# A change to a kernel

A Trainium2 kernel in raw Bass. Each change is traced through the code before it is run; then its result is given, and at the end why.

## The inputs

From the reference program:

~~~python
D_MODEL = 1024
BATCH = 1
SEQ = 512
DEPTH = 2
HEAD_DIM = 64
H_A = 8
KV_RANK = 128
H_IDX = 8
D_IDX = 64
TOPK_MAX = 256
H_B = 8
Q_BLOCK = 128
N_BUCKETS = 32
T5_MAX_DIST = 128
G_C = 8
CHUNK = 128
C_WIDTH = G_C * HEAD_DIM
G_D = 8
D_WIDTH = G_D * HEAD_DIM
CONV_W = 3
D_FF = 2816
N_EVEN = (DEPTH + 1) // 2
N_ODD = DEPTH // 2
ALPHA = (2.0 * DEPTH) ** 0.25
BETA = (8.0 * DEPTH) ** -0.25
LN_EPS = 1e-5
EVEN_WIDTHS = (H_A * HEAD_DIM, KV_RANK, H_IDX * D_IDX, D_IDX, H_IDX,
               H_B * HEAD_DIM, H_B * HEAD_DIM, H_B * HEAD_DIM, H_B)
ODD_WIDTHS = (C_WIDTH, C_WIDTH, D_WIDTH, D_WIDTH, D_WIDTH)
EVEN_PROJ = sum(EVEN_WIDTHS)
ODD_PROJ = sum(ODD_WIDTHS)
EVEN_MIX = H_A * HEAD_DIM + H_B * HEAD_DIM
ODD_MIX = C_WIDTH + D_WIDTH
DEPTH_2 = 1
CTX_LEN = 256
GRID_W = 64
ATT_HEADS = 8
ATT_KV_HEADS = 2
ATT_GROUP = ATT_HEADS // ATT_KV_HEADS
ATT_HEAD_DIM = 64
ATT_WIDTH = ATT_HEADS * ATT_HEAD_DIM
ATT_KV_WIDTH = ATT_KV_HEADS * ATT_HEAD_DIM
ROPE_THETA = 10000.0
def setup_inputs(seed=0):
    out = dict(first_inputs(seed))
    for name, value in second_inputs(seed + 1).items():
        if name != "x":
            out[name + "_2"] = value
    return out
def setup_inputs(seed=0):
    import zlib
    import numpy as np
    out = dict(_drawn_inputs(seed))
    spreads = {}
    factors = {'rel_bias': 3.224,
     'od_sgu_g': 8.0,
     'od_sgu_b': 3.558,
     'ctx_2': 6.271,
     'c_ctx_2': 2.825,
     'b_mod_2': 2.71,
     'g_norm1_2': 8.0,
     'g_q_2': 8.0,
     'g_k_2': 8.0,
     'lb_raw_2': 8.0,
     'g_hg_2': 8.0,
     'g_norm2_2': 8.0,
     'g_final_2': 2.732}
    for name, (base, spread) in spreads.items():
        noise = np.random.default_rng([zlib.crc32(name.encode()), seed]).standard_normal(out[name].shape)
        drawn = base * np.exp(spread * noise) if base else spread * noise
        out[name] = __import__('jax').numpy.asarray(drawn.astype(out[name].dtype))
    for name, factor in factors.items():
        out[name] = (out[name] * factor).astype(out[name].dtype)
    return out
~~~

## The kernel

This version passes the check below. Parts that the changes do not touch are left out, as marked.

~~~python
import math
from contextlib import ExitStack
import concourse.bass as bass
import numpy as np
from concourse import mybir
F32 = mybir.dt.float32
F32R = mybir.dt.float32r
U8 = mybir.dt.uint8
ALU = mybir.AluOpType
ACT = mybir.ActivationFunctionType
AX = mybir.AxisListType
P = 128
D = 1024
KD = D // P
# ... lines 15 to 17 left out
HEADS, HD = 8, 64
D_IDX = 64
# ... lines 20 to 39 left out
RAW, SPLIT = 4, 2
CHUNK = 11 * P
class Weights:
    def __init__(self, signals, dram, kt, before):
        self.dram, self.n, self.kt, self.cols = dram, dram.shape[0], kt, kt * P
        self.before, self.next, self.order = before, None, None
        self.loaded, self.high, self.low, self.used = signals
        self.c0 = before.c0 + before.n if before else 0
        self.l0 = [before.l0[s] + len(range(s, before.n, RAW)) if before else 0 for s in range(RAW)]
        self.freed = [before.c0 + max(range(s, before.n, SPLIT)) + 1 if before else 0 for s in range(SPLIT)]
# ... lines 50 to 56 left out
def build(nc, A, out):
    with ExitStack() as ctx:
# ... lines 59 to 81 left out
        mean_of = keep("mean_of", [P, P])
# ... lines 83 to 88 left out
        bank = [psum[:, b * T:(b + 1) * T] for b in range(8)]
        signals = ([sem(f"w_loaded{s}") for s in range(RAW)], sem("w_high"), sem("w_low"), sem("w_used"))
        W, before = {}, None
        for name, kt in (("ev_in", KD), ("ev_out", KD), ("up0", KD), ("down0", NFF // 2),
                         ("od_in", KD), ("od_out", KD), ("up1", KD), ("down1", NFF // 2),
                         ("sb_in", KD), ("sb_out", KD), ("up2", KD), ("down2", NFF // 2)):
            W[name] = Weights(signals, A[name], kt, before)
            if before:
                before.next = W[name]
            before = W[name]
# ... lines 99 to 101 left out
        def prefetch(sp, w):
            for s in range(RAW):
                if w.before:
                    sp.wait_ge(w.low, w.before.c0 + max(range(s, w.before.n, RAW)) + 1)
# ... lines 106 to 115 left out
        def split_high(act, w, i, j):
# ... lines 117 to 120 left out
            elif w.before:
# ... lines 122 to 163 left out
        class Stage(Part):
# ... lines 165 to 224 left out
            def high(self, act, i, j, ahead):
                if ahead:
                    split_high(act, self.w, i, j + SPLIT)
                elif self.follow:
                    split_high(act, self.follow.w, 0, i * RAW + j + SPLIT - self.w.n)
            def low(self, dve, i, j, ahead):
                if ahead:
                    split_low(dve, self.w, i, j + SPLIT)
                elif self.follow:
# ... lines 234 to 248 left out
        at = ARENA
        hT, at = sb("ev_hT", [P, EV_N, T], at=at)
        near, at = sb("near_bias", [P, HEADS, 2 * P], at=at)
        far, at = sb("far_bias", [P, HEADS], at=at)
        w_uk, at = sb("w_uk", [P, 4, P], at=at)
        w_uv, at = sb("w_uv", [P, HEADS, HD], at=at)
        c_tm, at = sb("c_tm", [P, NB, P], at=at)
        v_tm, at = sb("v_tm", [P, NB, HEADS * HD], at=at)
        wtm, at = sb("wtm", [P, NB, HEADS], at=at)
        fq8, at = sb("fq8", [P, NB, HEADS], at=at)
        cumf, at = sb("cumf", [HEADS, T], at=at)
        causal, at = sb("causal", [P, P], at=at)
        ncum8, at = sb("ncum8", [P, HEADS, T], at=at)
        top8, at = sb("top8", [P, 8], at=at)
# ... lines 263 to 266 left out
        pTa, at = sb("pTa", [P, NB, 4, P], at=at)
        pTb, at = sb("pTb", [P, 2, NB, P], at=at)
        Xa_at = at
        Xa, at = sb("addend", [P, 3, T], at=at)
# ... lines 271 to 336 left out
        with nc.Block() as block:
# ... lines 338 to 365 left out
            def _(pool):
# ... lines 367 to 377 left out
                for u, (kind, i, h) in enumerate(units):
# ... lines 379 to 388 left out
                    else:
                        if h == 0 and i:
                            pool.wait_ge(a["mneg"], i)
                        elif h == 0:
# ... lines 393 to 402 left out
            def _(act):
# ... lines 404 to 413 left out
                act.dma_start(mean_of[:, :], A["mean_of"]).then_inc(s_par, 16)
# ... lines 415 to 417 left out
                def log_gates(part):
                    f = hT[0:HEADS, EV_MISC, :]
                    cf = A["place"]["b_f"]
                    if part == 0:
                        act.wait_ge(s_par, 48)
                        act.wait_ge(acc_free[0], ev.f0[0] + 2)
                        nc.scalar.activation(lf[:, 0, :], f, ACT.Abs, bias=cols[0:HEADS, cf:cf + 1]).then_inc(a["lsig"], 1)
                    elif part == 1:
                        act.wait_ge(a["lsig"], 1)
                        nc.scalar.activation(lf[:, 1, :], lf[:, 0, :], ACT.Exp, scale=-1.0).then_inc(a["lsig"], 1)
                    else:
                        act.wait_ge(a["lsig"], 2)
                        nc.scalar.activation(lf[:, 2, :], lf[:, 1, :], ACT.Ln, bias=1.0).then_inc(a["lsig"], 1)
                def relu(n):
# ... lines 432 to 436 left out
                    nc.scalar.activation(rbuf[:, n % 2, 0:n_w], bank[2 + n % 3][:, 0:n_w], ACT.Relu,
                                         scale=float(D_IDX) ** -0.5).then_inc(a["relu"], 1)
# ... lines 439 to 442 left out
                for c in range(GROUP_FROM):
# ... lines 444 to 461 left out
                    for h in spreads(c):
                        act.wait_ge(a["spread"], h + 1)
                        nc.scalar.activation(ncum8[:, h, :], bank[5][:, :], ACT.Copy, scale=-8.0).then_inc(a["spread_out"], 1)
# ... lines 465 to 467 left out
                def queries_out(i, half):
                    act.wait_ge(a["index"], row_queries(i, half))
                    nc.scalar.activation(qlT[:, i % 2, 4 * half:4 * half + 4, :], bank[6][:, :].rearrange("p (h q) -> p h q", h=4),
                                         ACT.Copy, scale=float(HD) ** -0.5).then_inc(a["relu"], 1)
# ... lines 472 to 487 left out
                def step(s):
                    if s < len(units):
# ... lines 490 to 492 left out
                        nc.scalar.activation(t, t, ACT.Exp, bias=stat[:, 0, s:s + 1], scale=-1.0,
# ... lines 494 to 532 left out
            def _(dve):
# ... lines 534 to 600 left out
                def step(s):
# ... lines 602 to 605 left out
                    if s < len(units):
# ... lines 607 to 612 left out
                        nc.vector.tensor_tensor_reduce(
                            out=tl[:, s % RING, 0:n], in0=logits_bank(s)[:, 0:n], in1=Xa[:, s % 3, 0:n],
                            scale=-1.0 if kind == "a" else -float(HD) ** -0.5, scalar=3.0e38, op0=ALU.add, op1=ALU.min,
# ... lines 616 to 622 left out
                    if s in o_b_low:
                        m, src, count = o_b_low[s]
                        dve.wait_ge(a["o_b_hi"], count)
# ... lines 626 to 650 left out
            def _(pe):
                w = W["ev_in"]
                def index(n):
# ... lines 654 to 656 left out
                    elif n == 0:
# ... lines 658 to 803 left out
        hidH, at = sb("hidH", [P, NFF, T], F32R, at=HID)
        hidL, at = sb("hidL", [P, NFF, T], F32R, at=at)
        scratch = at - 9 * T * 4
        sq, at_s = sb("sq", [P, 2, T], at=scratch)
        rstd, at_s = sb("rstd", [P, T], at=at_s)
        yt, at_s = sb("y", [P, 3, T], at=at_s)
        ht, at_s = sb("h", [P, 3, T], at=at_s)
        zsum, at = sb("zsum", [P, T], at=at)
        ab, at = sb("gate_value", [P, 2, T], at=at)
        hid, at = sb("hid", [P, T], at=at)
# ... lines 814 to 816 left out
        csil, at = sb("c_silu", [P, D], at=MOD)
        cctx, at = sb("cctx_silu", [P, D], at=at)
        mod_raw, at = sb("mod_raw", [P, 2, D], at=at)
        mod_part, at = sb("mod_part", [P, RAW, 2], at=at)
        mod_product = psum[:, 2 * T:2 * T + D]
        mod_in = [sem(f"mod_in{s}") for s in range(2)]
        c_in, c_silu, mod_used, mod_kept, mod_evac = map(sem, ("c_in", "c_silu", "mod_used", "mod_kept", "mod_evac"))
        mod_tiles = modT[:, :, :].rearrange("p (i j) v -> p i j v", j=RAW)
        class Modulation:
            rest, both = mod_n - mod_ctx, mod_ctx
            loops = (mod_n - mod_ctx) // RAW
            def load(self, pool, s, c):
                pool.dma_start(mod_raw[:, s, :], A["mod"][c]).then_inc(mod_in[s], 16)
            def silu(self, act):
                act.wait_ge(c_in, 32)
                nc.scalar.activation(csil[:, :], csil[:, :], ACT.Silu).then_inc(c_silu, 1)
                nc.scalar.activation(cctx[:, :], cctx[:, :], ACT.Silu).then_inc(c_silu, 1)
            def load_rest(self, pool):
                pool.dma_start(csil[:, :], A["c_rows"][0]).then_inc(c_in, 16)
                pool.dma_start(cctx[:, :], A["c_rows"][1]).then_inc(c_in, 16)
                for n in range(2):
                    self.load(pool, n, mod_ctx + n)
                for n in range(2, RAW):
                    pool.wait_ge(mod_used, n - 1)
                    self.load(pool, n % 2, mod_ctx + n)
                with pool.Fori(1, self.loops) as i:
                    for j in range(RAW):
                        pool.wait_ge(mod_used, i * RAW + (j - 1))
                        self.load(pool, j % 2, i * RAW + (mod_ctx + j))
            def load_both(self, pool):
                for n in range(2):
                    pool.wait_ge(mod_used, self.rest - 1 + n)
                    self.load(pool, n, n)
                for n in range(2, self.both):
                    pool.wait_ge(mod_used, self.rest + 2 * (n - 1))
                    self.load(pool, n % 2, n)
            def row_sums(self, s, silu, column):
                return nc.vector.tensor_tensor_reduce(out=mod_product, in0=mod_raw[:, s, :], in1=silu[:, :], scale=1.0, scalar=0.0,
                                                      op0=ALU.mult, op1=ALU.add, accum_out=column)
            def sum_rest(self, dve, i, j):
                dve.wait_ge(mod_in[j % 2], i * 32 + (16 * (j // 2) - 16))
                if j == 0:
                    dve.wait_ge(mod_kept, i)
                if j:
                    dve.wait_ge(mod_used, i * RAW + (j - RAW))
                self.row_sums(j % 2, csil, mod_part[:, j, 0:1]).then_inc(mod_used, 1)
                if j == RAW - 1:
                    dve.wait_ge(mod_used, i * RAW)
                    nc.vector.tensor_copy(mod_tiles[:, i + (mod_ctx // RAW - 1), :, 0], mod_part[:, :, 0]).then_inc(mod_kept, 1)
            def sum_both(self, dve, i, j):
                dve.wait_ge(mod_in[j % 2], i * 32 + (16 * (j // 2) + 8 * self.rest + 16))
                if j == 0:
                    dve.wait_ge(mod_kept, i + (self.loops + 1))
                dve.wait_ge(mod_used, i * (2 * RAW) + (self.rest + 2 * j))
                self.row_sums(j % 2, cctx, mod_part[:, j, 1:2]).then_inc(mod_used, 1)
                dve.wait_ge(mod_used, i * (2 * RAW) + (self.rest + 2 * j + 1))
                self.row_sums(j % 2, csil, mod_part[:, j, 0:1]).then_inc(mod_used, 1)
                if j == RAW - 1:
                    dve.wait_ge(mod_used, i * (2 * RAW) + (self.rest + 2 * RAW))
                    nc.vector.tensor_copy(mod_tiles[:, i, :, :], mod_part[:, :, :]).then_inc(mod_kept, 1)
            def finish(self, dve):
                bm = A["place"]["b_mod"]
                dve.wait_ge(mod_kept, self.loops + self.both // RAW + 1)
                for v, n in enumerate((mod_n, mod_ctx)):
                    nc.vector.tensor_tensor(modT[:, 0:n, v], modT[:, 0:n, v], cols[:, bm:bm + n], ALU.add).then_inc(mod_evac, 1)
                dve.wait_ge(mod_evac, 2)
                for n, (scale, v, g) in enumerate(((8, 0, "g1"), (32, 0, "g2"), (8, 1, "g1"))):
                    g0 = A["place"][g]
                    nc.vector.scalar_tensor_tensor(gmod[:, n, :], modT[:, scale:scale + KD, v], 1.0, cols[:, g0:g0 + KD],
                                                   ALU.add, ALU.mult).then_inc(mod_evac, 1)
        s_zsum = sem("z_summed")
        s_out = sem("stored")
        nm = {n: sem("norm_" + n) for n in ("off", "sq", "zsq", "mean", "mean_sq", "var", "xc", "sum", "rstd", "y", "affine", "high")}
        count = dict.fromkeys([*nm, "zsum", "tap", "conv", "silu", "hid", "hid_hi", "hid_lo", "warm"], 0)
        ff = {n: sem("ffn_" + n) for n in ("tap", "conv", "silu", "hid", "hid_hi", "hid_lo")}
        def load_table(function):
            n, e = take("warm", 1), A["place"]["eps"]
            nc.scalar.activation(warm[:, n:n + 1], cols[:, e:e + 1], function)
        def take(name, n):
            count[name] += n
            return count[name] - n
        zsq, tile_sq = hid, ab
        class Residual(Stage):
            def __init__(self, w, right, per, gate=None, hidden=None, x_base=None, mods=None):
                super().__init__(w, right, per, x_base)
                self.gate, self.hidden, self.mods = gate, hidden, mods
# ... lines 903 to 909 stand in the diff
            def written(self, eng, t):
                i, r = t
                nt = RAW // self.per
                if self.gate is None:
                    eng.wait_ge(nm["off"], i * nt + (self.c["off"] + r + 1))
                eng.wait_ge(acc_free[r % 2], i * (nt // 2) + (self.f0[r % 2] + r // 2 + 2))
            def last_written(self, eng):
                self.written(eng, (self.w.n // RAW, -1))
            def after_tiles(self, eng, body):
                for j in range(RAW):
                    body(0, j, RAW > j and j + SPLIT < self.w.n)
                chunks(eng, self.w.n, body, RAW)
            def gpsimd(self, pool):
                if self.mods:
                    self.mods.load_both(pool)
            def after_chunk(self, pe, j):
                if j == 2 and self.gate is None:
                    pe.wait_ge(acc_free[0], self.f0[0] + 2)
                    nc.tensor.matmul(bank[6][:, :], mean_of[:, :], xT[:, 0, :], start=True, stop=True).then_inc(nm["mean"], 1)
            def tensor(self, pe):
                if self.x_base is not None:
                    self.first_chunks(pe)
                else:
                    for j in range(RAW):
                        self.chunk(pe, 0, j)
                        self.after_chunk(pe, j)
                tiles(pe, self.w.n, lambda i, j: self.chunk(pe, i, j), RAW)
            def square(self, act, i, r):
                nt = RAW // self.per
                self.written(act, (i, r))
                if not (isinstance(i, int) and i * nt + r < 2):
                    act.wait_ge(nm["zsq"], i * nt + (self.c["zsq"] + r))
                nc.scalar.activation(tile_sq[:, r % 2, :], xT[:, i * nt + r, :], ACT.Square).then_inc(nm["sq"], 1)
            def scalar(self, act):
                self.first_high(act)
                def chunk(i, j, ahead):
                    t = j // self.per
                    if isinstance(i, int) and i * RAW + j == self.w.n - 1:
                        load_table(ACT.Ln)
                        self.square(act, i, t)
                        return
                    self.high(act, i, j, ahead)
                    if j % self.per == self.per - 1:
                        if not isinstance(i, int) or i or t >= self.begun:
                            self.square(act, i, t)
                        elif t == self.begun - 1:
                            for n in range(self.begun):
                                self.square(act, 0, n)
                self.after_tiles(act, chunk)
            def vector(self, dve):
                self.first_low(dve)
                if self.hidden is not None:
                    dve.wait_ge(ff["hid_lo"], self.hidden)
                if self.gate is None:
                    nc.vector.memset(zsum[:, :], 0.0).then_inc(s_zsum, 1)
                nc.vector.memset(zsq[:, :], 0.0).then_inc(nm["zsq"], 1)
                nt = RAW // self.per
                def take_off(i, r, scale):
                    dve.wait_ge(nm["mean"], self.c["mean"] + 1)
                    x = xT[:, i * nt + r, :]
                    nc.vector.scalar_tensor_tensor(x, bank[6][:, :], scale, x, ALU.mult, ALU.add).then_inc(nm["off"], 1)
                def add_tile(i, r):
                    self.written(dve, (i, r))
                    dve.wait_ge(s_zsum, i * nt + (self.c["zsum"] + r + 1))
                    nc.vector.tensor_tensor(zsum[:, :], zsum[:, :], xT[:, i * nt + r, :], ALU.add).then_inc(s_zsum, 1)
                def add_square(i, r):
                    dve.wait_ge(nm["sq"], i * nt + (self.c["sq"] + r + 1))
                    dve.wait_ge(nm["zsq"], i * nt + (self.c["zsq"] + r + 1))
                    nc.vector.tensor_tensor(zsq[:, :], zsq[:, :], tile_sq[:, r % 2, :], ALU.add).then_inc(nm["zsq"], 1)
                def chunk(i, j, ahead):
                    b, r = self.bank_of(j), j // self.per
                    first = isinstance(i, int) and i * nt + r < self.begun
                    if self.mods:
                        self.mods.sum_both(dve, i, j)
                    if j % self.per < self.per - 1:
                        self.low(dve, i, j, ahead)
                        return
                    x = xT[:, i * nt + r, :]
                    if not first:
                        add_square(i, r - 1)
                        if self.gate is None:
                            take_off(i, r, -KD / ALPHA)
                            dve.wait_ge(nm["off"], i * nt + (self.c["off"] + r + 1))
                    self.finished(dve, i, j)
                    if self.gate is None:
                        ins = nc.vector.scalar_tensor_tensor(x, x, ALPHA, bank[b][:, :], ALU.mult, ALU.add)
                    else:
                        ins = nc.vector.scalar_tensor_tensor(x, bank[b][:, :], modT[:, i * nt + (self.gate + r), 0:1], x,
                                                             ALU.mult, ALU.add)
                    self.emptied(ins, j)
                    if isinstance(i, int) and i * RAW + j == self.w.n - 1:
                        return
                    self.low(dve, i, j, ahead)
                    if first and r == self.begun - 1:
                        for n in range(self.begun):
                            if self.gate is None:
                                dve.wait_ge(acc_free[n % 2], self.f0[n % 2] + n // 2 + 2)
                                take_off(0, n, -float(KD))
                        for n in range(self.begun):
                            if self.gate is None:
                                add_tile(0, n)
                            if n:
                                add_square(0, n - 1)
# ... lines 1013 to 1018 stand in the diff
                self.low(dve, 0, self.w.n - 1, False)
        def keep_clock(pe, number):
            for _ in range(number):
                nc.tensor.matmul(bank[5][:, 0:P], mean_of[:, :], ident[:, :], start=True, stop=True)
        class Norm(Part):
            def __init__(self, kind, x, gain, shift, eps, right=None, ready=None, n=T, source=None, before=None):
                self.kind, self.x, self.gain, self.shift, self.eps, self.n = kind, x, gain, shift, eps, n
                self.right, self.source, self.before = right, source, before
                ln = kind == "ln"
                self.c = {m: take(m, k) for m, k in (
# ... lines 1029 to 1035 stand in the diff
            def summed(self):
                return self.at("sum", KD - 1 if self.source else 0)
            def full_there(self, eng, t):
                if t % 2 == 0:
                    eng.wait_ge(nm["affine"], self.at("affine", t // 2))
                else:
                    eng.wait_ge(nm["high"], self.at("high", t if self.right else t // 2))
            def full_of(self, t):
                return self.x[:, t, :] if self.kind == "ln" else ht[:, t % 3, 0:self.n]
            def tensor(self, pe):
                if self.c["rstd"]:
                    pe.wait_ge(nm["rstd"], self.c["rstd"])
                if self.kind == "ln":
                    pe.wait_ge(s_zsum, self.zsum)
                    pe.wait_ge(nm["off"], self.before.c["off"] + KD)
                    nc.tensor.matmul(bank[6][:, :], mean_of[:, :], zsum[:, :], start=True, stop=False)
                    self.before.last_written(pe)
                    nc.tensor.matmul(bank[6][:, :], mean_of[:, :], self.x[:, KD - 1, :], start=False, stop=True).then_inc(nm["mean"], 1)
                if self.c["var"] and not self.source:
# ... lines 1055 to 1067 stand in the diff
                                     start=t == 0, stop=t == KD - 1).then_inc(nm["sum"], 1)
            def scalar(self, act):
# ... lines 1070 to 1081 stand in the diff
                    nc.scalar.activation(r, bank[6][:, :], ACT.Square).then_inc(nm["mean_sq"], 1)
                    self.before.last_high(act)
                    act.wait_ge(nm["var"], self.at("var", 0))
                    var = r
                else:
                    if self.before:
                        self.before.last_high(act)
                    act.wait_ge(nm["sum"], self.summed())
                    var = bank[7][:, 0:self.n]
                nc.scalar.activation(r, var, ACT.Ln, bias=cols[:, e:e + 1]).then_inc(nm["rstd"], 1)
                act.wait_ge(nm["rstd"], self.at("rstd", 0))
                nc.scalar.activation(r, r, ACT.Exp, scale=-0.5).then_inc(nm["rstd"], 1)
                if self.right:
                    for t in range(KD):
                        act.wait_ge(nm["y"], self.at("y", t))
                        if t % 2:
                            self.full(act, t)
                        nc.scalar.activation(self.right[0][:, t, :], yt[:, t % 3, 0:self.n], ACT.Identity, bias=self.shift(t),
                                             scale=self.gain(t)).then_inc(nm["high"], 1)
            def full(self, act, t):
                act.wait_ge(nm["y"], self.at("y", t))
                if self.kind == "rms" and t >= 3:
                    act.wait_ge(self.ready[0], self.ready[1] + t - 2)
                ins = nc.scalar.activation(self.full_of(t), yt[:, t % 3, 0:self.n], ACT.Identity, bias=self.shift(t), scale=self.gain(t))
                if not self.right:
                    ins.then_inc(nm["high"], 1)
            def centre(self, dve, t):
                if self.kind == "ln" and t < KD:
                    nc.vector.tensor_tensor(self.x[:, t, :], self.x[:, t, :], bank[6][:, :], ALU.subtract).then_inc(nm["xc"], 1)
            def vector(self, dve):
                if self.kind == "ln":
                    dve.wait_ge(nm["mean_sq"], self.at("mean_sq", 0))
                    self.centre(dve, 0)
                    dve.wait_ge(nm["sum"], self.summed())
                    nc.vector.tensor_tensor(rstd[:, :], bank[7][:, :], rstd[:, :], ALU.subtract).then_inc(nm["var"], 1)
                if self.before:
                    self.before.last_low(dve)
                for t in range(1, 4):
                    self.centre(dve, t)
                dve.wait_ge(nm["rstd"], self.at("rstd", 1))
                for t in range(KD + 1):
                    if t < KD:
                        if t >= 3 and self.kind != "final":
# ... lines 1125 to 1136 stand in the diff
                        v = t - 1
                        self.full_there(dve, v)
                        dve.wait_ge(nm["high"], self.at("high", v))
                        nc.vector.tensor_tensor(self.right[1][:, v, :], self.full_of(v), self.right[0][:, v, :].bitcast(F32),
                                                ALU.subtract).then_inc(self.ready[0], 1)
                    if t >= 2:
                        self.centre(dve, t + 2)
            def gpsimd(self, pool):
                if self.kind == "final":
                    return
                for t in range(0, KD, 2):
                    pool.wait_ge(nm["y"], self.at("y", t))
                    if self.kind == "rms" and t >= 3:
                        pool.wait_ge(self.ready[0], self.ready[1] + t - 2)
                    nc.gpsimd.tensor_scalar(self.full_of(t), yt[:, t % 3, 0:self.n], self.gain(t), self.shift(t), ALU.mult, ALU.add)\
                        .then_inc(nm["affine"], 1)
        class Up(Stage):
            def __init__(self, w, x_base, taps=None, mods=None):
                super().__init__(w, X, 1, x_base)
                self.taps, self.mods = taps, mods
                conv = taps is not None
                self.c = {n: take(n, m) for n, m in (("tap", 2 * NFF * conv), ("conv", 2 * NFF * conv), ("silu", NFF * conv),
                                                     ("hid", NFF * conv), ("hid_hi", NFF), ("hid_lo", NFF))}
                self.done = self.c["hid_lo"] + NFF
            def pair(self, name, i, j):
                return i * 2 + (self.c[name] + j // 2 + 1)
            def tap(self, i, j, n):
                return col[:, i * (3 * RAW) + (self.taps + 3 * j + n), :]
            def scalar(self, act):
                load_table(ACT.Silu)
                self.first_high(act)
                def tile(i, j, ahead):
                    gate, value = ab[:, 0, :], ab[:, 1, :]
                    if self.taps is None:
                        if j % 2 == 0:
                            self.finished(act, i, j)
                            self.emptied(nc.scalar.activation(gate, bank[0][:, :], ACT.Silu), j)
                    else:
                        if j % 2:
                            act.wait_ge(acc_free[0], self.free_at(i, j - 1) + 1)
                            nc.scalar.activation(gate, gate, ACT.Silu).then_inc(ff["silu"], 1)
                        self.finished(act, i, j)
                        nc.scalar.activation(value if j % 2 else gate, bank[j % 2][:, :], ACT.Copy,
                                             scale=self.tap(i, j, 2)).then_inc(ff["tap"], 1)
                    self.high(act, i, j, ahead)
                    if j % 2:
                        if self.taps is None:
                            act.wait_ge(acc_free[1], self.free_at(i, j) + 1)
                        else:
                            act.wait_ge(ff["hid"], self.pair("hid", i, j))
                        nc.scalar.activation(hidH[:, i * 2 + j // 2, :], hid[:, :], ACT.Copy).then_inc(ff["hid_hi"], 1)
                if self.mods:
                    for j in range(RAW):
                        tile(0, j, True)
                    self.mods.silu(act)
                chunks(act, self.w.n, tile, RAW if self.mods else 0)
            def gpsimd(self, pool):
                if self.mods:
                    self.mods.load_rest(pool)
            def vector(self, dve):
                self.first_low(dve)
                def tile(i, j, ahead):
                    b = j % 2
                    if self.taps is not None:
                        acc, y = bank[b], ab[:, b, :]
                        dve.wait_ge(ff["tap"], i * RAW + (self.c["tap"] + j + 1))
                        nc.vector.scalar_tensor_tensor(y[:, 1:T], acc[:, 0:T - 1], self.tap(i, j, 1), y[:, 1:T],
                                                       ALU.mult, ALU.add).then_inc(ff["conv"], 1)
                        dve.wait_ge(ff["conv"], i * RAW + (self.c["conv"] + j + 1))
                        self.emptied(nc.vector.scalar_tensor_tensor(y[:, 2:T], acc[:, 0:T - 2], self.tap(i, j, 0), y[:, 2:T],
                                                                    ALU.mult, ALU.add), j)
                    if b:
                        if self.taps is None:
                            dve.wait_ge(acc_free[0], self.free_at(i, j - 1) + 1)
                            self.finished(dve, i, j)
                            dve.wait_ge(ff["hid_lo"], self.pair("hid_lo", i, j) - 1)
                            self.emptied(nc.vector.tensor_tensor(hid[:, :], ab[:, 0, :], bank[1][:, :], ALU.mult), j)
                        else:
                            dve.wait_ge(ff["silu"], self.pair("silu", i, j))
                            dve.wait_ge(acc_free[1], self.free_at(i, j) + 1)
# ... lines 1217 to 1276 left out
        csq, at = sb("ctx_square", [P, 2, LC], at=place_c)
        czsq, at = sb("ctx_square_sum", [P, LC], at=at)
        crstd, at = sb("ctx_rstd", [P, LC], at=at)
        cy, at = sb("ctx_y", [P, 2, LC], at=at)
        cfull, at = sb("ctx_full", [P, 2, LC], at=at)
        assert at <= MOD
        cx = {n: sem("ctx_" + n) for n in ("sq", "zsq", "mean", "rstd", "y", "high", "full")}
        class Context:
# ... lines 1285 to 1287 left out
            def square(self, act, t):
                act.wait_ge(s_ctx, 16)
                if t >= 2:
                    act.wait_ge(cx["zsq"], t - 1)
                nc.scalar.activation(csq[:, t % 2, :], cT[:, t, :], ACT.Square).then_inc(cx["sq"], 1)
            def add_square(self, dve, t):
                dve.wait_ge(cx["sq"], t + 1)
                if t == 0:
                    nc.vector.tensor_copy(czsq[:, :], csq[:, 0, :]).then_inc(cx["zsq"], 1)
                else:
                    dve.wait_ge(cx["zsq"], t)
                    nc.vector.tensor_tensor(czsq[:, :], czsq[:, :], csq[:, t % 2, :], ALU.add).then_inc(cx["zsq"], 1)
            def mean(self, pe):
                pe.wait_ge(cx["zsq"], KD)
                nc.tensor.matmul(bank[7][:, 0:LC], mean_of[:, :], czsq[:, :], start=True, stop=True).then_inc(cx["mean"], 1)
            def rstd_log(self, act):
                e = A["place"]["eps"] + 1
                act.wait_ge(cx["mean"], 1)
                nc.scalar.activation(crstd[:, :], bank[7][:, 0:LC], ACT.Ln, bias=cols[:, e:e + 1]).then_inc(cx["rstd"], 1)
            def rstd_exp(self, act):
                act.wait_ge(cx["rstd"], 1)
                nc.scalar.activation(crstd[:, :], crstd[:, :], ACT.Exp, scale=-0.5).then_inc(cx["rstd"], 1)
# ... lines 1310 to 1316 left out
            def high(self, act, t):
# ... lines 1318 to 1320 left out
                nc.scalar.activation(cH[:, t, :], cy[:, t % 2, :], ACT.Identity, bias=modT[:, t, 1:2], scale=gmod[:, 2, t:t + 1])\
# ... lines 1322 to 1335 left out
        od_hT, at = sb("od_hT", [P, OD_N, T], at=ARENA)
        sgu_w, at = sb("sgu_w", [P, HEADS, P], at=at)
        sgu_b, at = sb("sgu_b", [P, 4, P], at=at)
        sgu_g, at = sb("sgu_g", [P, HEADS * HD], at=at)
        vtm, at = sb("v_gated", [P, NB, HEADS * HD], at=at)
        mixb, _ = sb("mixed", [P, 4, T], at=at)
        vsq, at = sb("v_square", [P, NB, HEADS * HD], at=at)
        vst, at = sb("v_stat", [P, 3, NB * HEADS], at=at)
# ... lines 1344 to 1349 left out
        class OddMixer(Project):
# ... lines 1351 to 1400 left out
            def scalar(self, act):
                self.first_high(act)
                k, e = A["place"]["od_conv"], A["place"]["eps"]
                def tap(m):
                    act.wait_ge(o["gz"], m + 1)
                    nc.scalar.activation(od_hT[:, OD_GC + m, :], od_hT[:, OD_Z + m, :], ACT.Copy,
                                         scale=col[:, k + 3 * m + 2, :]).then_inc(o["tap"], 1)
# ... lines 1408 to 1413 left out
                for c in range(OD_N - 1):
# ... lines 1415 to 1417 left out
                    if c == 7:
                        act.wait_ge(o["own"], 7)
                        nc.scalar.activation(vsq[:, :, :], vtm[:, :, :], ACT.Square).then_inc(o["square"], 1)
# ... lines 1421 to 1425 left out
                    if c == 9:
                        act.wait_ge(o["own"], 8)
                        nc.scalar.activation(vst[:, 2, :], vst[:, 1, :], ACT.Ln, bias=cols[:, e:e + 1], scale=1.0 / HD)\
# ... lines 1429 to 1431 left out
                        nc.scalar.activation(vst[:, 2, :], vst[:, 2, :], ACT.Exp, scale=-0.5).then_inc(o["rstd"], 1)
# ... lines 1433 to 1446 left out
            def vector(self, dve):
# ... lines 1448 to 1507 left out
                for c in range(OD_N):
# ... lines 1509 to 1514 left out
                    if 2 <= c < 6:
                        ctx_norm.add_square(dve, 2 * c - 4)
                        ctx_norm.add_square(dve, 2 * c - 3)
# ... lines 1518 to 1529 left out
        def layer(l, out_name, x_base=None, mods=None):
            n = [Residual(W[out_name], X, 1, x_base=x_base)]
            n.append(Norm("ln", xT, param(f"ln_g{l}0"), param(f"ln_b{l}0"), 0, X, (x_ready, take("x_ready", KD)), before=n[0]))
# ... lines 1533 to 1535 left out
        count["x_ready"] = KD
        stages = layer(0, "ev_out", mods=mods)
        stages[0].primed = True
        stages.append(Norm("ln", xT, param("ln_g01"), param("ln_b01"), 0, X, (x_ready, take("x_ready", KD)), before=stages[-1]))
        stages.append(OddMixer(W["od_in"], stages[-1].ready[1]))
        stages += layer(1, "od_out", x_base=stages[-1].x0)
        stages.append(Norm("ln", xT, param("ln_g11"), param("ln_b11"), 0, before=stages[-1]))
        stages.append(Norm("rms", xT, lambda t: gmod[:, 0, t:t + 1], lambda t: modT[:, t, 0:1], 1, X,
                           (x_ready, take("x_ready", KD)), source=stages[-1]))
# ... lines 1545 to 1577 left out
        sb_hT, at = sb("sb_hT", [P, SB_TILES, T], at=ARENA)
        sb_hc, at = sb("sb_hc", [P, CTX_TILES, LC], at=at)
        REGION = at
        kx, at = sb("gla_k", [P, 4, T], at=at)
        mixed, at = sb("gla_mixed", [P, 3, T], at=at)
        ksum, at = sb("gla_key_sum", [P, T], at=at)
        kds, at = sb("gla_keys_decayed", [P, 5 * P], at=at)
        kd_tm, at = sb("gla_kd_tm", [P, 5, P], at=at)
        inside, at = sb("gla_inside", [P, T], at=at)
        LATE = at
        eb, at = sb("gla_since", [P, 3, T], at=at)
        state, at = sb("gla_state", [P, 2, NB, P], at=at)
        aT, at = sb("gla_weights", [P, 2, NB, P], at=at)
        v_tm7, at = sb("gla_v_tm", [P, 2, NB + 2, P], at=at)
        turn64, at = sb("rope_turn", [P, P], at=at)
        mean64, at = sb("mean_of_head", [P, P], at=at)
# ... lines 1594 to 1600 left out
        lbs, at = sb("gla_lb", [P, 6, U7], at=split_at + 3 * CHUNK * 4 + SLACK)
        gain_hg, at = sb("gla_gain", [P, 1], at=at)
        assert at <= split_end
        rope, at = sb("rope", [P, 4, T], at=CTX_AT)
        nrot, at = sb("head_rot", [P, 2, T], at=at)
        nsin, at = sb("head_sin", [P, 2, T], at=at)
        qst, at = [], CTX_AT
# ... lines 1608 to 1612 left out
        kall, at = sb("keys", [P, NK], at=REGION + 2 * T * 4)
        kst, at = sb("keys_split", [P, 2, 2, NK], F32R, at=at)
        vall, at = sb("values", [P, KT, P], at=at)
        st2, at = sb("stat2", [P, 3, 32], at=at)
        assert at <= LATE
        pT2, at = sb("probs_t", [P, KT, 4, P], at=LATE)
        pr2, at = sb("probs2", [P, 4, NK], at=ARENA + 8 * T * 4)
# ... lines 1620 to 1624 left out
        b = {n: sem("sec_" + n) for n in ("scaled", "sq", "mean", "rstd", "gain", "rot", "cos", "sin", "roped", "k_hi", "k_lo", "q_hi",
                                          "q_lo", "v_turned", "v_out", "logits", "max", "exp", "recip", "norm", "prob_t", "prob_out", "pv", "o_hi", "o_lo")}
        g = {n: sem("gla_" + n) for n in (
            "lb", "inside", "sig", "fg", "k", "ln", "scan", "diff", "exp", "mult", "level", "pred", "to_end", "kd", "turned",
            "turned_out", "kv", "state", "ksum", "diag", "diag_out", "o", "sq", "mean", "rstd", "y")}
# ... lines 1630 to 1698 left out
        class SecondMixer(Stage):
# ... lines 1700 to 1719 left out
            def gpsimd(self, pool):
# ... lines 1721 to 1746 left out
                def rotated(v):
                    pool.wait_ge(b["gain"], v + 1)
# ... lines 1749 to 1762 left out
                    nc.gpsimd.tensor_tensor(mk, halves(kx[:, u % 4, :], u, l)[1], ek, ALU.mult).then_inc(g["mult"], 1)
# ... lines 1764 to 1773 left out
            def scalar(self, act):
# ... lines 1775 to 1802 left out
                def prepare(u):
# ... lines 1804 to 1810 left out
                    for p in range(3):
                        c = p + d
                        nc.scalar.activation(kds[:, blk(p)], bx(u)[:, blk(c)], ACT.Exp, bias=bx(u)[:, last(u, c)], scale=-1.0)
                    nc.scalar.activation(kds[:, 3 * P:5 * P], bc(u), ACT.Exp, bias=bc(u)[:, last(u, 0, LC)], scale=-1.0)\
# ... lines 1815 to 1835 left out
                def o_out(hd):
# ... lines 1837 to 1839 left out
                    nc.scalar.activation(osq, bank[7][:, :], ACT.Square, scale=HG_SCALE)
                    nc.scalar.activation(hq(hd), bank[7][:, :], ACT.Copy).then_inc(g["sq"], 1)
                def o_rstd(hd):
# ... lines 1843 to 1845 left out
                    nc.scalar.activation(ors, bank[7][:, :], ACT.Ln, bias=cols[:, e:e + 1]).then_inc(g["rstd"], 1)
                    act.wait_ge(g["rstd"], 2 * hd + 1)
                    nc.scalar.activation(ors, ors, ACT.Exp, scale=-0.5).then_inc(g["rstd"], 1)
# ... lines 1849 to 1872 left out
                def head_square(n):
                    self.there(act, SB_LIST.index(("q", n - 2) if n >= 2 else ("k", 0)))
                    nc.scalar.activation(nrs[n], head_tile(n), ACT.Square).then_inc(b["sq"], 1)
# ... lines 1876 to 1878 left out
                def head_rstd():
                    for n in range(NT):
                        act.wait_ge(b["rstd"], n + 1)
                        nc.scalar.activation(nrs[n], nrs[n], ACT.Ln, bias=cols[:, e:e + 1]).then_inc(b["rstd"], 1)
                    for n in range(NT):
                        act.wait_ge(b["rstd"], NT + n + 1)
                        nc.scalar.activation(nrs[n], nrs[n], ACT.Exp, scale=-0.5).then_inc(b["rstd"], 1)
# ... lines 1886 to 1926 left out
                for u in range(U2 + HIGH + 1):
# ... lines 1928 to 1934 left out
                    if u < U2:
# ... lines 1936 to 1938 left out
                        nc.scalar.activation(pr2[:, u % 4, :], wide[:, logit_cols(u)], ACT.Exp, bias=st2[:, 0, u:u + 1],
# ... lines 1940 to 1951 left out
            def vector(self, dve):
# ... lines 1953 to 2014 left out
                def head_gain(v):
                    n = turned(v)
                    dve.wait_ge(b["sq"], n + 1)
                    nc.vector.tensor_scalar(head_tile(n), head_tile(n), gain_of(n), None, ALU.mult).then_inc(b["gain"], 1)
# ... lines 2019 to 2100 left out
            def tensor(self, pe):
                w = self.w
                self.first_pair(pe)
                def part(c, ctx, k0):
# ... lines 2105 to 2107 left out
                    elif k0 == 0 and CTX_DONE[c] > 1:
# ... lines 2109 to 2150 left out
                def diagonal(hd):
# ... lines 2152 to 2154 left out
                    elif hd:
# ... lines 2156 to 2170 left out
                def mean(hd):
                    pe.wait_ge(g["sq"], hd + 1)
                    nc.tensor.matmul(bank[7][:, :], mean_of[:, :], osq, start=True, stop=True).then_inc(g["mean"], 1)
# ... lines 2174 to 2192 left out
                def head_mean(n):
                    pe.wait_ge(b["sq"], n + 1)
# ... lines 2195 to 2197 left out
                    elif n == 1:
# ... lines 2199 to 2202 left out
                def head_turn(v):
                    pe.wait_ge(b["gain"], v + 1)
# ... lines 2205 to 2223 left out
                def logits(u):
# ... lines 2225 to 2227 left out
                    elif u == 0:
# ... lines 2229 to 2282 left out
        stages.append(Norm("rms", xT, lambda t: gmod[:, 1, t:t + 1], lambda t: modT[:, 24 + t, 0:1], 1, X,
                           (x_ready, take("x_ready", KD)), before=stages[-1]))
        stages.append(Up(W["up2"], stages[-1].ready[1]))
        stages.append(Residual(W["down2"], (hidH, hidL), 2, gate=40, hidden=stages[-1].done))
        stages.append(Norm("final", xT, param("gf"), None, 1, before=stages[-1]))
# ... lines 2288 to 2295 left out
def rope_constants():
# ... lines 2297 to 2309 left out
    scale = np.float32(HD ** -0.5)
    return np.kron(np.eye(2), turn).T, np.stack([c * scale, s * scale, c, s], axis=1)
# ... lines 2312 to 2320 left out
def layout(i):
# ... lines 2322 to 2357 left out
    a["mean_of"] = np.full((P, P), 1.0 / D, np.float32)
# ... lines 2359 to 2414 left out
~~~

## The check

Each version is built for the chip and then run in the instruction-level simulator with its race detector on. The run must end, and the outputs must be finite and agree with the reference within bounds. A version can fail by a data race, a semaphore race, a deadlock, NaN or inf, wrong values, a read of memory that it has not written, or a refusal by the build. The simulator fills memory that was never written with NaN and refuses most reads of bytes that still belong to an earlier tile. The race detector takes semaphore waits and drains, with what follows from them, as order. Queue order serves between TensorE's matmuls and transposes, except in the row-tile case below; on another engine it does not order a compute instruction's write after an earlier compute instruction's read, whatever the distance. It also counts as data races, when nothing orders them, two engines on one PSUM bank and 32-partition quadrant, reads included; two matmuls from different row tiles of one tiling mode into one bank and quadrant; and two Pool instructions in which different Q7 cores both read or both write the same 16 partitions, the cores being counted from each operand's start partition. A wait on an engine's compute instruction covers its earlier compute instructions. Most reads of SBUF or PSUM bytes last written under another tensor's name are refused, padding included.

## Change 1, to the kernel above

~~~diff
--- before.py
+++ after.py
@@ -903,7 +903,7 @@
                 self.begun = 3 if per == 1 else 2
                 ln = gate is None
                 self.c = {n: take(n, m) for n, m in (("zsum", KD * ln), ("mean", 1 * ln), ("off", KD * ln), ("sq", KD),
-                                                     ("zsq", KD))}
+                                                     ("zsq", KD + 1))}
             def right_ready(self, pe, j):
                 if self.hidden is not None:
                     pe.wait_ge(ff["hid_lo"], self.hidden - (self.per - 1 - j) * self.w.kt)
@@ -1013,6 +1013,7 @@
                     elif not first and self.gate is None:
                         add_tile(i, r)
                 self.after_tiles(dve, chunk)
+                add_square(self.w.n // RAW, -1)
             def last_high(self, act):
                 self.high(act, 0, self.w.n - 1, False)
             def last_low(self, dve):
@@ -1029,7 +1030,7 @@
                     ("mean", ln), ("mean_sq", ln), ("var", ln), ("xc", KD * ln), ("rstd", 2),
                     ("high", KD if right else KD // 2 * ln), ("sq", KD if source else 0), ("sum", KD if source else 1),
                     ("y", KD), ("affine", KD // 2 * (kind != "final")))}
-                self.zsum, self.zsq = count["zsum"], count["zsq"]
+                self.zsum, self.zsq, self.squares = count["zsum"], count["zsq"], count["sq"]
                 self.ready = ready
             def at(self, name, t):
                 return self.c[name] + t + 1
@@ -1055,13 +1056,11 @@
                     pe.wait_ge(nm["var"], self.c["var"])
                 if not self.source:
                     pe.wait_ge(nm["zsq"], self.zsq)
-                    nc.tensor.matmul(bank[7][:, :], mean_of[:, :], zsq[:, :], start=True, stop=False)
-                    pe.wait_ge(nm["sq"], self.before.c["sq"] + KD)
-                    nc.tensor.matmul(bank[7][:, :], mean_of[:, :], tile_sq[:, (KD - 1) % 2, :], start=False, stop=True)\
-                        .then_inc(nm["sum"], 1)
+                    nc.tensor.matmul(bank[7][:, :], mean_of[:, :], zsq[:, :], start=True, stop=True).then_inc(nm["sum"], 1)
                     if self.right:
                         keep_clock(pe, 16)
                     return
+                keep_clock(pe, 14)
                 for t in range(KD):
                     pe.wait_ge(nm["sq"], self.at("sq", t))
                     nc.tensor.matmul(bank[7][:, 0:self.n], mean_of[:, :], sq[:, t % 2, 0:self.n],
@@ -1070,12 +1069,13 @@
                 if self.source:
                     load_table(ACT.Ln)
                     for t in range(KD):
+                        act.wait_ge(nm["y"], self.source.at("y", t))
+                        if t >= 2:
+                            act.wait_ge(nm["sum"], self.at("sum", t - 2))
+                        nc.scalar.activation(sq[:, t % 2, 0:self.n], yt[:, t % 3, 0:self.n], ACT.Square, bias=self.source.shift(t),
+                                             scale=self.source.gain(t)).then_inc(nm["sq"], 1)
                         if t % 2:
                             self.source.full(act, t)
-                        self.source.full_there(act, t)
-                        if t >= 2:
-                            act.wait_ge(nm["sum"], self.at("sum", t - 2))
-                        nc.scalar.activation(sq[:, t % 2, 0:self.n], self.x[:, t, :], ACT.Square).then_inc(nm["sq"], 1)
                 e, r = A["place"]["eps"] + self.eps, rstd[:, 0:self.n]
                 if self.kind == "ln":
                     act.wait_ge(nm["mean"], self.at("mean", 0))
@@ -1125,12 +1125,16 @@
                             self.full_there(dve, t - 3)
                             if self.right:
                                 dve.wait_ge(nm["high"], self.at("high", t - 3))
+                            else:
+                                dve.wait_ge(nm["sq"], self.squares + t - 2)
                         if self.kind == "final":
                             y = self.x[:, t, :]
                             nc.vector.scalar_tensor_tensor(y, y, self.gain(t), rstd[:, :], ALU.mult, ALU.mult).then_inc(nm["y"], 1)
                             continue
                         if self.kind == "ln":
                             dve.wait_ge(nm["xc"], self.at("xc", t))
+                        elif self.source:
+                            self.source.full_there(dve, t)
                         nc.vector.tensor_tensor(yt[:, t % 3, 0:self.n], self.x[:, t, :], rstd[:, 0:self.n], ALU.mult)\
                             .then_inc(nm["y"], 1)
                     if t and self.right:
~~~

### Trace

1. The hunks, in order.
 - `Residual.c`: `zsq` takes `KD + 1`, not `KD`.
 - `Residual.vector`: `add_square(self.w.n // RAW, -1)` after the tiles. It touches `tile_sq`, `zsq`, `nm["sq"]` and `nm["zsq"]`.
 - `Norm.__init__`: new `self.squares`, a base for `nm["sq"]`.
 - `Norm.tensor`: one matmul over `zsq` into bank 7 replaces two. The sourced norm gains `keep_clock(pe, 14)` on bank 5.
 - `Norm.scalar`, sourced: the square reads `yt` with the source's gain and shift. It stands before `source.full`, and `source.full_there(act, t)` goes.
 - `Norm.vector`: an `nm["sq"]` wait for a norm without `right`, and `source.full_there(dve, t)` for a sourced one.

2. Does the added square hit the right tile? With `per` 1, `nt` is 4. `w.n` of 8 chunks gives i = 2, so i*nt + r = 7. With `per` 2, `nt` is 2 and 16 chunks give i = 4, again 7. The slot is -1 % 2 = 1, which is 7 % 2. The waits are sq >= c+8 and zsq >= c+8. The memset supplies 1 and tiles 0 to 6 supply 7, so zsq is exactly c+8, and the new add makes it c+9. That matches `KD + 1` and the norm's `self.zsq`, since the norm is constructed after its residual.

3. Can that wait lock? ACT's last `square` waits for `written`, which is the DVE emptying of tile 7 and, for `ln`, the last `off`. It also waits for zsq >= c+7, which the add of tile 5 supplies. All of these are issued on DVE before the new add, so ACT proceeds and DVE follows. No cycle.

4. The single matmul on bank 7 waits for zsq c+9, with start and stop both true. The sum of eight squares is the same as before. The dropped `sq` wait is carried by the DVE add that waited for it. An earlier norm's read of bank 7 is covered by the `rstd` wait at the top of `tensor` and by the `var` wait, and the context's `Ln` on ACT by the `zsq` wait, through ACT's later squares. Closed.

5. `keep_clock(pe, 14)` writes bank 5, columns 0 to 127, from `mean_of` and `ident`. Earlier norms with `right` already run such matmuls there. In the neighbouring printed stages, the modulation product uses banks 2 and 3, the norm 6 and 7, and the context mean 7. No printed access to bank 5 by another engine stands beside it. Later stages' lines are partly left out.

6. Sourced square values: `full` computes gain*y + shift into `x`. The new ACT op computes Square(scale*y + bias) with the same two columns. The Trainium skill gives ACTIVATE as func(scale*in + bias), with per-partition pointers allowed. The value is the same up to rounding. The `sq` buffer at `scratch` overlays the end of `hidL`, whose PE reads precede the `mean` matmul that ACT waited for. Slot reuse waits for sum t-2. Closed.

7. Is `yt` held long enough within the source norm? It has three slots. DVE at t = 3 rewrites slot 0. It waits for `full_there(0)` and for sq >= squares+1, the square of tile 0. At t = 7 it waits for `full_there(4)` and sq >= squares+5, the square of tile 4. `squares` equals the rms norm's `c["sq"]`, because that norm is the next one constructed and nothing printed takes `sq` between them. Progress: ACT square 0 needs only y(0), square 2 needs sum(0), and PE gets there after `rstd`. No cycle.

8. What did the removed `full_there(act, t)` order? For even t it was `wait_ge(nm["affine"], source.at("affine", t // 2))`, the Pool instruction that reads `yt[:, t % 3]` and writes `x`. Formerly ACT waited for all four Pool instructions before its squares. The chain sq, sum, `rstd` then carried Pool's completion to the rms norm's DVE. Does the new DVE wait replace it?

9. The source norm's last slots: y(5) in slot 2, y(6) in slot 0 and y(7) in slot 1. Pool reads y(6) from slot 0 in its fourth `tensor_scalar`, raising `affine` to c+4. ACT reads y(5) and y(7) in `full` and in its squares.

10. The rms norm on DVE: `before` is None, `centre` does nothing for `rms`, and DVE waits for `rstd` at 1, c+2. ACT raised it after squares 0 to 7, `full(7)` and the sum. A wait on an ACT instruction covers ACT's earlier ones, so slots 1 and 2 are safe.

11. At rms t = 0, the t >= 3 branch is skipped. `self.source.full_there(dve, 0)` waits for `affine` >= c + 0 + 1 = c+1, which is Pool's tile 0. Then `tensor_tensor(yt[:, 0, :], ...)` writes slot 0. Pool's read of slot 0 for tile 6 is signalled only by c+4.

12. Is c+4 met on another path? DVE in the source norm waited at most for tile 4, c+3, at t = 7; tile 5 would need t = 8, where the branch is not entered. ACT's squares wait for `y`, and `full(7)` for y(7). PE waits for `sq` and `rstd`. None waits for `affine`. DVE first waits for c+4 at rms t = 6, through `source.full_there(dve, 6)`, six tiles after the write. Pool's next instruction, rms affine 0, follows y(0) and orders nothing backwards.

13. So Pool's read of `yt[:, 0, :]` for tile 6 and DVE's write of rms y(0) to the same bytes have no order between them. In time Pool will probably have finished, because two ACT squares, the sum, Ln and Exp intervene, so values would likely stay right. The detector takes semaphores as order, not elapsed time.

14. Remaining reads: rms reads of `x` at t are covered by `source.full_there(dve, t)` for both parities. Pool's rms writes to `ht` touch nothing the source used.

15. Weighing: counts, sums, banks and progress all hold. The one fault is the write-after-read on `yt` slot 0 between Pool and DVE, unordered on every schedule. The forecast is a data race at the sourced rms norm's first `yt` write.

Verdict before the run: it fails with a data race (chance of passing: 6 in 100).

### Result

The version failed with a data race.

~~~text
RaceCondition: Single-core race (core 0)
WRITE(y_3429) without proper synchronization with prior op READ(y_3429) which is Pool instruction #202, but this WRITE is only synchronized with Pool instructions through #201.
Prior Instruction I-12576 :  PL TensorScalarPtr wait:S[norm_y]>=31 out=[dt.float32@xT_52_set+3072:[[4096, 128], [1, 512]]] in=[dt.float32@y_3429_set:[[1536, 128], [1, 512]], dt.float32@cols_57_set+237:[[434, 128], [1, 1]], dt.float32@cols_57_set+245:[[434, 128], [1, 1]]] op0=AluOpType.mult reverse0=False op1=AluOpType.add reverse1=False apply_transpose=False is_tensor_scalar_addr=False is_scalar_tensor_tensor=False is_tensor_tensor_scan=False negate_second_output=False  update:S[norm_affine]++1
Current Instruction I-7097 : DVE TensorTensor wait:S[norm_affine]>=13 out=[dt.float32@y_3429_set:[[1536, 128], [1, 512]]] in=[dt.float32@xT_52_set:[[4096, 128], [1, 512]], dt.float32@rstd_3428_set:[[512, 128], [1, 512]]] op=AluOpType.mult  update:S[norm_y]++1
~~~

## Trying a fix

Steps 11 to 13 found it: Pool #202 is tile 6 (`norm_y`>=31), DVE writes `yt` slot 0 after `norm_affine`>=13, and #201 is tile 4, waited for earlier. The repair must supply `norm_affine`>=16 before that write; other printed norms have `right` or leave `yt` alone.

~~~diff
--- before.py
+++ after.py
@@ -1135,5 +1135,5 @@
                             dve.wait_ge(nm["xc"], self.at("xc", t))
                         elif self.source:
-                            self.source.full_there(dve, t)
+                            self.source.full_there(dve, t if t % 2 else KD - 2)
                         nc.vector.tensor_tensor(yt[:, t % 3, 0:self.n], self.x[:, t, :], rstd[:, 0:self.n], ALU.mult)\
                             .then_inc(nm["y"], 1)
~~~

At t = 0 DVE now waits for the source's fourth `affine`, so Pool's read of tile 6 precedes the slot 0 write. Slots 1 and 2 stay covered through `rstd`. Pool needs only y(6) for it, so no cycle arises. Later `affine` increments follow rms y(0), hence the counted ones. No count changes. The remaining risk is a hidden fault, such as bank 5 use in left-out lines. Chance of passing: 88 in 100.

The patched version passed the check.

The run confirms the diagnosis and the unchanged counts for the check; the patched version was not run on a chip. The patch cures the fault: at t = 0 `full_there(dve, KD - 2)` puts the missing order before the write. It gives up starting rms tile 0 while Pool still works on the source's tile 6; DVE had already waited for tile 4 at the source's t = 7. The waits at t = 2, 4 and 6 now repeat that count, which the wait at t = 0 has already met.

## Why change 1 failed

The deciding rule comes from the message: a write needs synchronization after another engine's earlier read of the same bytes, and elapsed time gives none. Before the change, ACT's `self.source.full_there(act, t)` protected these lines, and the order reached DVE through `sq`, `sum` and `rstd`. The Trainium skill's architecture page calls unsynced concurrent access by independent engines a real hazard. A chip is therefore exposed too, though the intervening `sum`, `Ln` and `Exp` make corruption unlikely; not run.

The trace in hindsight. The forecast was right, and steps 11 to 13 decided it.

Step 12 is false in "DVE first waits for c+4 at rms t = 6", and with it "six tiles after the write". The `rms` norm has `right`, so at t = 1 `self.full_there(dve, v)` with v = 0 waits for `norm_affine` >= 17, which already implies 16. That still follows the write of y(0), so the finding stands.

Step 5 on bank 5 rested partly on left-out lines. The patched version keeps those matmuls and passes, which settles that doubt for the check.

To carry over. When a wait is moved from one engine to another, find which last reads of a rotating buffer the old wait covered transitively, and check that the next stage's first write to each slot is still ordered, by the new wait or by another path, after that slot's last reads, not just after tile 0's.
